# A change to a kernel

A Trainium2 kernel in Tile. Each change is traced through the code before it is run; then its result is given, and at the end why.

## The inputs

From the reference program:

~~~python
D_MODEL = 1024
BATCH = 1
SEQ = 256
DEPTH = 2
CHUNK = 64
Q_BLOCK = 128
ROPE_THETA = 10000.0
RMS_EPS = 1e-6
D_FF = 2816
DA_HEADS = 4
DA_HEAD_DIM = 64
DA_V_DIM = 2 * DA_HEAD_DIM
DA_WIDTH = DA_HEADS * DA_V_DIM
ML_HEADS = 4
ML_QK_DIM = 64
ML_V_DIM = 128
ML_WIDTH = ML_HEADS * ML_V_DIM
ML_CONV = 4
ML_QK_COLS = 2 * ML_HEADS * ML_QK_DIM
MIX_WIDTH = DA_WIDTH + ML_WIDTH
COLS = (DA_HEADS * 2 * DA_HEAD_DIM, DA_HEADS * 2 * DA_HEAD_DIM, DA_WIDTH,
        ML_QK_COLS, ML_WIDTH, ML_WIDTH, 2 * ML_HEADS)
SPLIT_IDX = tuple(int(s) for s in np.cumsum(COLS)[:-1])
IN_COLS = int(sum(COLS))
kernel_name = 'hybrid_diffattn_mlstm_macaron'
_drawn_inputs = setup_inputs
def setup_inputs(seed: int = 0) -> dict:
    key = jax.random.key(seed)
    ks = jax.random.split(key, 13)
    f32 = jnp.float32
    x = jax.random.normal(ks[0], (BATCH, SEQ, D_MODEL), f32)
    ffn_w_in = jax.random.normal(ks[1], (DEPTH, 2, D_MODEL, 2 * D_FF), f32) * D_MODEL ** -0.5
    ffn_w_out = jax.random.normal(ks[2], (DEPTH, 2, D_FF, D_MODEL), f32) * D_FF ** -0.5
    norm_gains = 1.0 + 0.05 * jax.random.normal(ks[3], (DEPTH, 6, D_MODEL), f32)
    mix_w_in = jax.random.normal(ks[4], (DEPTH, D_MODEL, IN_COLS), f32) * D_MODEL ** -0.5
    mix_w_out = jax.random.normal(ks[5], (DEPTH, MIX_WIDTH, D_MODEL), f32) * MIX_WIDTH ** -0.5
    da_lambda = 0.1 * jax.random.normal(ks[6], (DEPTH, 4, DA_HEAD_DIM), f32)
    da_subln_g = 1.0 + 0.05 * jax.random.normal(ks[7], (DEPTH, DA_V_DIM), f32)
    ml_conv_w = jax.random.normal(ks[8], (DEPTH, ML_CONV, ML_QK_COLS), f32) * ML_CONV ** -0.5
    ml_conv_b = 0.01 * jax.random.normal(ks[9], (DEPTH, ML_QK_COLS), f32)
    ml_gate_b = jnp.concatenate([
        0.1 * jax.random.normal(ks[10], (DEPTH, ML_HEADS), f32),
        jax.random.uniform(ks[11], (DEPTH, ML_HEADS), f32, minval=3.0, maxval=6.0)], axis=-1)
    ml_norm_g = 1.0 + 0.05 * jax.random.normal(ks[12], (DEPTH, ML_V_DIM), f32)
    return {'x': x, 'ffn_w_in': ffn_w_in, 'ffn_w_out': ffn_w_out, 'norm_gains': norm_gains,
            'mix_w_in': mix_w_in, 'mix_w_out': mix_w_out, 'da_lambda': da_lambda,
            'da_subln_g': da_subln_g, 'ml_conv_w': ml_conv_w, 'ml_conv_b': ml_conv_b,
            'ml_gate_b': ml_gate_b, 'ml_norm_g': ml_norm_g}
def setup_inputs(seed=0):
    import zlib
    import numpy as np
    out = dict(_drawn_inputs(seed))
    spreads = {}
    factors = {'ml_conv_b': 7.249}
    for name, (base, spread) in spreads.items():
        noise = np.random.default_rng([zlib.crc32(name.encode()), seed]).standard_normal(out[name].shape)
        drawn = base * np.exp(spread * noise) if base else spread * noise
        out[name] = __import__('jax').numpy.asarray(drawn.astype(out[name].dtype))
    for name, factor in factors.items():
        out[name] = (out[name] * factor).astype(out[name].dtype)
    return out
~~~

## The kernel

This version passes the check below. Parts that the changes do not touch are left out, as marked.

~~~python
import contextlib
import math
import numpy as np
import concourse.bass as bass
from concourse import mybir
F32 = mybir.dt.float32
F32R = mybir.dt.float32r
AF = mybir.ActivationFunctionType
ALU = mybir.AluOpType
AX = mybir.AxisListType
PSUM = bass.MemoryType.PSUM
P = 128
D = 1024
S = 256
NT = S // P
L = 2
DFF = 2816
NC_FF = DFF // 256
KT = D // P
CH = 64
# ... lines 21 to 26 stand in the diff
PIECES_MIX = 2 * len(MIX_GROUPS) + 4
PIECES_LAYER = 2 * PIECES_FFN + PIECES_MIX
C1 = (("wg", (L, KT, 8)), ("rope", (2, NT, 64)), ("convw", (L, 4, 4)), ("convb", (L, 4)),
      ("gda", (L,)), ("gml", (L,)), ("gateb", (L, 8)))
def _lam_init(l):
    return 0.8 - 0.6 * math.exp(-0.3 * l)
def _pack(inp):
# ... lines 34 to 39 left out
    def ffn(at, l, f):
# ... lines 41 to 46 left out
        for piece in order + [b[NC_FF - 1]]:
            w[at] = piece
            at += 1
    for l in range(L):
        at = l * PIECES_LAYER
        ffn(at, l, 0)
        at += PIECES_FFN
        for n, lo in enumerate(MIX_GROUPS):
# ... lines 55 to 71 left out
    rope = np.stack([np.concatenate([cos, cos], 1), np.concatenate([-sin, sin], 1)])
# ... lines 73 to 79 left out
    parts = {
        "wg": m_in[:, :, 3072:3080].reshape(L, KT, P, 8).transpose(2, 0, 1, 3),
        "rope": rope.reshape(2, NT, P, 64).transpose(2, 0, 1, 3),
        "convw": np.asarray(inp["ml_conv_w"]).reshape(L, 4, 4, P).transpose(3, 0, 2, 1),
        "convb": np.asarray(inp["ml_conv_b"]).reshape(L, 4, P).transpose(2, 0, 1),
        "gda": np.asarray(inp["da_subln_g"]).T,
        "gml": np.asarray(inp["ml_norm_g"]).T,
        "gateb": everywhere(inp["ml_gate_b"]),
    }
    arrays["c1"] = np.concatenate([parts[n].reshape(P, -1) for n, _ in C1], 1)
    arrays["mask"] = mask
    arrays["scan"] = np.ascontiguousarray(np.broadcast_to(scan.reshape(1, 512), (36, 512)))
    return arrays
class _Trunk:
    def __init__(self, tc, a, out, pools):
        self.tc, self.nc, self.a, self.out = tc, tc.nc, a, out
        self.const, self.wr, self.wl, self.wh, self.tr, self.k2, self.k4, self.ded, self.hp, self.sm, self.ps = pools
        self.piece_at = 0
        self.n = 0
        self.turns = []
        self.halves = 0
        self.lend = True
# ... lines 102 to 108 stand in the diff
        tag, bufs = self.TAGS.get(nm, ("k2", 4))
        return self.k2.tile(list(shape), dt, tag=tag, bufs=bufs, name=self.name(nm))
    def t4(self, nm, shape):
        return self.k4.tile(list(shape), F32, tag="k4", name=self.name(nm))
    def small(self, nm, shape, bufs=None):
        return self.sm.tile(list(shape), F32, tag=nm, name=self.name(nm))
    def junk_tile(self, n=512):
        return self.k2.tile([P, n], mybir.dt.bfloat16, tag="junk", bufs=2, name=self.name("junk"))
    def bank(self, tag, shape=(P, 512)):
        return self.ps.tile(list(shape), F32, tag=tag, name=self.name(tag))
    def bank_pin(self):
        return self.ps.tile([P, 512], F32, tag="pin", bufs=2, name=self.name("pin"))
    def bank_tr(self, shape=(P, 512)):
        return self.ps.tile(list(shape), F32, tag="ptr", bufs=2, name=self.name("ptr"))
    def bank_bk(self, shape=(P, 512)):
        return self.ps.tile(list(shape), F32, tag="bk", bufs=4, name=self.name("bk"))
    def constants(self):
        t = self.const.tile([P, P + L * 3 * KT], F32, name="c_0")
        self.nc.sync.dma_start(t, self.a["c0"])
        self.ident, self.gpre = t[:, 0:P], t[:, P:]
    def constants_mix(self):
# ... lines 130 to 132 left out
        at = 0
# ... lines 134 to 143 left out
        nc.gpsimd.tensor_scalar(self.gml, self.gml, 0.5, None, op0=ALU.mult)
        self.wgh = self.const.tile([P, L, KT, 8], F32R, name="c_wgh")
        self.wgl = self.const.tile([P, L, KT, 8], F32R, name="c_wgl")
        ia = nc.scalar.activation(self.wgh, self.wg, AF.Copy)
        iv = nc.vector.tensor_tensor(self.wgl, self.wg, self.wgh.bitcast(F32), op=ALU.subtract)
        mraw = self.t2("mraw", (P, P))
# ... lines 150 to 152 left out
        nc.scalar.activation(self.mask, mraw, AF.Copy)
        self.after(nc.scalar.activation(self.identr, self.ident, AF.Copy), [ia])
        lamv = self.t2("lamv", (P, L, 4, 64))
        self.after(nc.sync.dma_start(lamv.rearrange("p l a b -> p l (a b)"), a["lam"].partition_broadcast(P)), [self.load])
        prod = self.t2("lamp", (P, L, 2, 64))
        nc.vector.tensor_tensor(prod, lamv[:, :, 0::2, :], lamv[:, :, 1::2, :], op=ALU.mult)
        sums = self.const.tile([P, L, 2], F32, name="c_lams")
        nc.vector.tensor_reduce(sums, prod, axis=AX.X, op=ALU.add)
        self.lamsum = sums
        self.neglam = self.const.tile([P, L], F32, name="c_neglam")
        self.g2 = self.ded.tile([P, NT, 2, 2, 32], F32, name="g2")
        nc.gpsimd.memset(self.g2, 0.0)
# ... lines 165 to 182 stand in the diff
            self.tc.add_manual_dep(ins.ins, o.ins.name, mybir.DependencyInfo(
                mybir.DependencyClass.NoSync, mybir.DependencyReason.DATA), reason="turn")
    def table(self, name, last=None):
        self.loaded = self.nc.scalar.preload_act_table_set(name)
        self.after(self.loaded, self.users + ([last] if last else []))
        self.users = []
    def func(self, *args, **kw):
        i = self.nc.scalar.activation(*args, **kw)
        self.after(i, [self.loaded])
        self.users.append(i)
        return i
    def piece(self):
        parts = self.begin_piece()
        return [parts(), parts()]
    def begin_piece(self):
        nc, i = self.nc, self.piece_at
        self.piece_at += 1
        step = 1024
        if i in self.early:
            raw, step = self.early[i], 512
        else:
            raw = self.raw_tile(i)
            self.load = nc.sync.dma_start(raw.rearrange("p a b -> p (a b)"), self.a["w"][i])
        js = iter(range(2))
        def part():
            j = next(js)
            if self.lend and self.halves % 10 in (2, 5, 8):
                lo = self.k4.tile([P, 1024], F32R, tag="k4", name=f"wl_{i}_{j}")
                hi = self.k4.tile([P, 1024], F32R, tag="k4", name=f"wh_{i}_{j}")
            else:
                lo = self.wl.tile([P, 1024], F32R, tag="wl", name=f"wl_{i}_{j}")
                hi = self.wh.tile([P, 1024], F32R, tag="wh", name=f"wh_{i}_{j}")
            self.halves += 1
            turns = self.turns.pop(0) if self.turns else ()
            for c in range(0, 1024, step):
                cs = slice(c, c + step)
                ia = nc.scalar.activation(hi[:, cs], raw[:, j, cs], AF.Copy)
                self.cast = ia
                iv = nc.vector.tensor_tensor(lo[:, cs], raw[:, j, cs], hi[:, cs].bitcast(F32), op=ALU.subtract)
                for oa, ov in turns:
                    self.after(ia, [oa] if oa else [])
                    self.after(iv, [ov] if ov else [])
            return hi, lo
        return part
# ... lines 227 to 246 left out
        bank = self.bank_bk()
        for _ in range(n):
            self.nc.tensor.matmul(bank, self.zero[:, 0:P], self.zero, start=True, stop=True)
    @staticmethod
    def cols(piece, k):
        c = slice((k % 2) * 512, (k % 2) * 512 + 512)
        hi, lo = piece[k // 2]
        return hi[:, c], lo[:, c]
    def mm3(self, ps, xh, xl, wh, wl, start, stop):
        mm = self.nc.tensor.matmul
        mm(ps, xh, wh, start=start, stop=False)
        mm(ps, xh, wl, start=False, stop=False)
        mm(ps, xl, wh, start=False, stop=stop)
    def rsqrt(self, ss, width=1):
# ... lines 261 to 280 left out
        self.last = (ia, iv)
        return th, tl
    def rstd(self, t, after=None):
        ss = self.small("ss", (P, 2))
        for hf in range(2):
            ia = self.nc.scalar.activation(self.junk_tile(), self.x[t][:, hf * 512:hf * 512 + 512], AF.Square,
                                           scale=1.0 / 32, accum_out=ss[:, hf:hf + 1])
# ... lines 288 to 294 left out
    def load_gpost(self, gi):
        g = self.const.tile([P, D], F32, tag="gpost", bufs=1, name=self.name("gpost"))
        self.after(self.nc.sync.dma_start(g, self.a["gpost"][gi].partition_broadcast(P)), [self.load])
        return g
    def postnorm(self, t, po, g, half):
        nc, x = self.nc, self.x[t]
        ss = self.small("ssp", (P, 2))
        for hf in range(2):
            ia = nc.scalar.activation(self.junk_tile(), po[hf], AF.Square, scale=1.0 / (16 if half else 32),
                                      accum_out=ss[:, hf:hf + 1])
# ... lines 305 to 311 left out
    def run(self, phases):
        xT, r, last = [], [], []
# ... lines 314 to 318 left out
        for ph in range(phases):
# ... lines 320 to 323 left out
            for step in (self.ffn if half else self.mixer)(now, ph):
# ... lines 325 to 335 left out
                elif step == "next":
                    if ph + 1 < phases:
                        xT, r, last = [], [], []
# ... lines 339 to 359 left out
    def ffn_split(self, h):
# ... lines 361 to 364 left out
        hh = self.hp.tile([P, 2, P], F32R, tag="hh", name=self.name("hh"))
        hl = self.hp.tile([P, 2, P], F32R, tag="hl", name=self.name("hl"))
        nc.scalar.activation(hh, ptr, AF.Copy)
        nc.vector.tensor_tensor(hl, ptr, hh.bitcast(F32), op=ALU.subtract)
# ... lines 369 to 371 left out
    def ffn(self, pre, gi_post):
# ... lines 373 to 378 left out
        def out_part(c, t, h, wo):
            hh, hl = h[t]
# ... lines 381 to 385 left out
        if not xT:
            xT += [[], []]
            pins = [self.bank_bk() for _ in range(NT)]
            w0 = []
            with self.tc.manual_schedule(engines={mybir.EngineType.PE}):
                def products(t, kh, ks):
                    for k in ks:
                        if w0[kh][k // 2] is None:
                            w0[kh][k // 2] = parts[kh]()
                        xh, xl = xT[t][kh]
                        self.mm3(pins[t], xh[:, k, :], xl[:, k, :], *self.cols(w0[kh], k),
                                 start=kh == 0 and k == 0, stop=kh == 1 and k == 3)
# ... lines 398 to 415 left out
            begin = 1
        else:
# ... lines 418 to 443 left out
            begin = 2
        for c in range(begin, NC_FF):
            ws = [self.piece(), self.piece()]
# ... lines 447 to 450 left out
            pins = [self.bank_pin() for _ in range(NT)]
# ... lines 452 to 467 left out
        h[1] = self.ffn_evac(pins[1], r[1])
        for p in pend[1:]:
            out_part(p[0], 0, *p[1:])
        yield "done", po[0], g
        for p in pend[:-1]:
            out_part(p[0], 1, *p[1:])
        yield "next"
        out_part(pend[-1][0], 1, *pend[-1][1:])
        yield "done", po[1], g
    def mixer(self, pre, gi_post):
        m = _Mixer(self, pre, gi_post // 3)
        ws = [self.piece(), self.piece()]
        self.lend = False
        ws1 = [self.piece()]
        pins, pins1 = [self.bank_pin()], [self.bank_pin()]
        m.part(0, 0, pins[0], ws[0])
        m.part(0, 1, pins[0], ws[1])
        m.gate_part(0)
        m.conv_input(0, pins[0])
        yield "second"
# ... lines 488 to 538 stand in the diff
        def outp(t, part, hf):
            for k in range(4):
                yh, yl = m.yT[t][part]
                self.mm3(po[t][hf], yh[:, k, :], yl[:, k, :], *self.cols(ws[2 * part + k // 2], 2 * (k % 2) + hf),
                         start=part == 0 and k == 0, stop=part == 1 and k == 3)
        outp(0, 0, 0)
# ... lines 545 to 554 stand in the diff
        outp(1, 1, 1)
        yield "done", po[1], gpost
    def lambdas(self):
        nc = self.nc
        self.func(self.lamsum, self.lamsum, AF.Exp)
        for i in range(L):
            n = self.neglam[:, i:i + 1]
            nc.vector.tensor_tensor(n, self.lamsum[:, i, 1:2], self.lamsum[:, i, 0:1], op=ALU.subtract)
            nc.vector.tensor_scalar(n, n, -_lam_init(i), None, op0=ALU.add)
class _Mixer:
    def __init__(self, tr, pre, l):
# ... lines 566 to 610 stand in the diff
    def part_step(self, t, kh, k, pin, w):
        xh, xl = self.xT[t][kh]
        self.tr.mm3(pin, xh[:, k, :], xl[:, k, :], *self.tr.cols(w, k), start=kh == 0 and k == 0, stop=kh == 1 and k == 3)
    def transposed(self, a, tag="ptr"):
        ptr = self.tr.bank_tr((P, 4, P)) if tag == "ptr" else self.tr.bank_bk((P, 4, P))
        for b in range(4):
            self.T(ptr[:, b, :], a[:, b * P:(b + 1) * P], self.tr.ident)
        return ptr
    def hilo(self, ptr, gain):
        th = self.tr.tr.tile([P, 4, P], F32R, tag="th", name=self.tr.name("yh"))
        tl = self.tr.tr.tile([P, 4, P], F32R, tag="tl", name=self.tr.name("yl"))
        self.act(th, ptr, AF.Copy, scale=gain)
        self.stt(tl, ptr, gain, th.bitcast(F32), op0=ALU.mult, op1=ALU.subtract)
        return th, tl
    def conv_input(self, t, pin):
        tr = self.tr
# ... lines 627 to 656 stand in the diff
        if t == 0:
            self.pgt = tr.bank_bk((8, NT, P))
        for kt in range(KT):
            xh, xl = (v[:, kt % 4, :] for v in self.xT[t][kt // 4])
            wh, wl = tr.wgh[:, l, kt, :], tr.wgl[:, l, kt, :]
# ... lines 662 to 694 stand in the diff
        tt(u, ptg[:, 0, :], bc, op=ALU.subtract)
        self.act(tr.ul[0:4, :], u[0:4], AF.Copy)
        nc.vector.tensor_tensor_scan(cm, tr.scan[:, 1, :], u, 0.0, op0=ALU.add, op1=ALU.max)
        mp = self.mp = tr.small("mp", (36, 4))
        nc.vector.memset(mp[:, 0:1], 0.0)
# ... lines 700 to 705 stand in the diff
    def c4(ap):
        return ap.rearrange("p (c j) -> p c j", c=4)
# ... lines 708 to 717 stand in the diff
        self.eE.append(eE)
    def gate_decays(self):
        tr, tt, c4 = self.tr, self.tt, self.c4
        bc, u, M = (v[0:4] for v in (self.bc, self.u, self.M))
        ex = self.ex = tr.t4("ex", (4, 3, S))
        tt(c4(ex[:, 0, :]), self.mp[0:4].unsqueeze(2).broadcast_to([4, 4, CH]), c4(M), op=ALU.subtract)
        tt(c4(ex[:, 1, :]), c4(u), c4(M)[:, :, CH - 1:CH].broadcast_to([4, 4, CH]), op=ALU.subtract)
        self.stt(ex[:, 2, :], bc, -1.0, M, op0=ALU.mult, op1=ALU.subtract)
# ... lines 726 to 732 stand in the diff
        for pr in range(2):
            self.mm(pdb[:, pr, :], tr.hotp[:, pr, :], self.ex[:, 0, :], start=True, stop=True)
        ptn = tr.bank_bk((P, 2, NT, 4))
        for i in range(2):
            for t in range(NT):
# ... lines 738 to 746 stand in the diff
        self.kwn = []
        for t in range(NT):
            for pr in range(2):
                self.T(ptk[:, t, pr, :], self.kT[:, pr, t * P:(t + 1) * P], tr.ident)
        for t in range(NT):
            kw = tr.t2("kwn", (P, 4, 64))
            self.tt(kw, ptk[:, t].rearrange("p a (h d) -> p (a h) d", h=2),
                    self.wem[:, 0, t, :].unsqueeze(2).broadcast_to([P, 4, 64]), op=ALU.mult)
            self.kwn.append(kw)
    def intra_weights(self, t):
# ... lines 757 to 764 stand in the diff
        v = pin.rearrange("p (g d) -> p g d", g=8)
        a, b = tr.t2("ra"), tr.t2("rb")
        a8 = a.rearrange("p (g d) -> p g d", g=8)
        b8 = b.rearrange("p (g d) -> p g d", g=8)
        with tr.tc.high_priority():
            stt(a8, v, self.r[t], tr.rope[:, 0, t, :].unsqueeze(1).broadcast_to([P, 8, 64]),
# ... lines 771 to 778 stand in the diff
        if t == 0:
            self.qkT.append(self.tr.t4("qkT", (P, 4, S)))
        self.act(self.qkT[i][:, :, t * P:(t + 1) * P], self.transposed(self.rot[2 * i + t]), AF.Copy, scale=scale)
    def values_da(self, pin, t):
# ... lines 783 to 789 stand in the diff
        if h0 == 0:
            self.aT[t] = tr.t2(f"aT{t}", (P, t + 1, 4, P))
            self.mx = tr.small("mx", (P, 2, 4))
            self.lsum[t] = tr.small("lsum", (P, 2, 4))
        hs = slice(h0, h0 + nh)
        pcs = []
        for c in range(2):
            rows = slice(c * 64, c * 64 + 64)
            pc = tr.bank_bk((P, nh, nk))
            for h in range(nh):
                self.mm(pc[:, h, :], self.qkT[0][rows, h0 + h, t * P:(t + 1) * P], self.qkT[1][rows, h0 + h, 0:nk],
                        start=True, stop=True)
            nc.vector.memset(pc[0:64, :, nk - 64:nk], BIG)
            nc.vector.tensor_reduce(self.mx[:, c, hs], pc, axis=AX.X, op=ALU.max, negate=True)
            pcs.append(pc)
        if t:
            p = [tr.t2("p", (P, 2, nk)) for _ in range(nh)]
        else:
            ts = [tr.t2("p", (P, 2, 2, nk)) for _ in range(nh // 2)]
            p = [ts[h // 2][:, h % 2] for h in range(nh)]
        self.p[t, h0] = p
        for h in range(nh):
            for c in range(2):
                tr.func(p[h][:, c, :], pcs[c][:, h, :], AF.Exp, bias=self.mx[:, c, h0 + h:h0 + h + 1],
                                accum_out=self.lsum[t][:, c, h0 + h:h0 + h + 1])
        if (t, h0) == (1, 2):
            tr.table("silu_and_others")
    def combine(self, t, h0):
        tr, nc, l = self.tr, self.tr.nc, self.l
        nk, nh = P * (t + 1), 4 // (t + 1)
        hs = slice(h0, h0 + nh)
        lsum, aT = self.lsum[t], self.aT[t]
        c1 = tr.small("c1", (P, nh))
        nc.vector.reciprocal(c1, lsum[:, 1, hs])
        self.stt(c1, c1, tr.neglam[:, l:l + 1], lsum[:, 0, hs], op0=ALU.mult, op1=ALU.mult)
        ptr = tr.bank_tr((P, t + 1, nh, P))
        for h in range(nh):
            p = self.p[t, h0][h]
            self.stt(p[:, 0, :], p[:, 1, :], c1[:, h:h + 1], p[:, 0, :], op0=ALU.mult, op1=ALU.add)
            for kt in range(t + 1):
                self.T(ptr[:, kt, h, :], p[:, 0, kt * P:(kt + 1) * P], tr.ident)
        self.act(aT[:, :, hs, :], ptr, AF.Copy)
    def attend(self, t):
        tr, l = self.tr, self.l
        po = tr.bank_bk((P, 4, P))
        for h in range(4):
            for kt in range(t + 1):
                self.mm(po[:, h, :], self.aT[t][:, kt, h, :], self.vd[:, kt, h * P:(h + 1) * P],
                        start=kt == 0, stop=kt == t)
        ss = tr.small("ssa", (P, 4))
        for h in range(4):
            self.act(tr.junk_tile(P), po[:, h, :], AF.Square, scale=2.0 ** -3.5, accum_out=ss[:, h:h + 1])
        l2 = tr.small("l2", (P, 4))
        self.tt(l2, self.lsum[t][:, 0, :], self.lsum[t][:, 0, :], op=ALU.mult)
        self.stt(ss, l2, EPS, ss, op0=ALU.mult, op1=ALU.add)
        sc = tr.rsqrt(ss, 4)
        y = tr.t2("y", (P, 4, P))
        self.tt(y, po, sc.unsqueeze(2).broadcast_to([P, 4, P]), op=ALU.mult)
        self.y[t] = y
    def attended(self, t):
        y = self.transposed(self.y[t].rearrange("p h e -> p (h e)"))
# ... lines 851 to 858 stand in the diff
        pd = tr.bank_bk((P, 2, P + 1))
        for pr in range(2):
            for hh in range(2):
                mm(pd[hh * 64:hh * 64 + 64, pr, :], self.kwn[t][rows, 2 * pr + hh, :], vx[rows, t, 2 * pr + hh, :],
                   start=True, stop=True)
        Cn = tr.small("C", (P, 2, P + 1), 3)
        if c == 0:
            nc.vector.tensor_copy(Cn, pd)
        else:
# ... lines 868 to 888 stand in the diff
        rh = tr.small("rhalf", (P, 1))
# ... lines 890 to 896 stand in the diff
        num = self.numerators(t)
        ss = tr.small("ssm", (P, 4))
        dm = tr.small("dm", (P, 4))
        for h in range(4):
            act(tr.junk_tile(P), num[h // 2][:, h % 2, 0:P], AF.Square, scale=2.0 ** -3.5, accum_out=ss[:, h:h + 1])
        for pr in range(2):
            act(dm[:, 2 * pr:2 * pr + 2], num[pr][:, :, P], AF.Abs)
        tt(dm, dm, self.wem[:, 1, t, :], op=ALU.max)
        tt(dm, dm, dm, op=ALU.mult)
        self.stt(ss, dm, EPS, ss, op0=ALU.mult, op1=ALU.add)
        self.ts(ss, ss, 1e-37, 1e37, op0=ALU.max, op1=ALU.min)
        sc = tr.rsqrt(ss, 4)
        y = tr.t2("hn", (P, 4, P))
        for pr in range(2):
            tt(y[:, 2 * pr:2 * pr + 2, :], num[pr][:, :, 0:P],
# ... lines 912 to 921 stand in the diff
        def pool(name, bufs, **kw):
            return st.enter_context(tc.tile_pool(name=name, bufs=bufs, **kw))
        pools = (pool("const", 1), pool("wr", 3), pool("wl", 7), pool("wh", 7), pool("tr", 6), pool("k2", 10), pool("k4", 6),
                 pool("ded", 1), pool("hp", 4), pool("sm", 2), pool("ps", 1, space=PSUM))
        tr = _Trunk(tc, a, out, pools)
        tr.x = [tr.const.tile([P, D], F32, name=f"x{t}") for t in range(NT)]
        tr.early = {}
        tr.start()
        tr.users = []
        tr.table("silu_and_others")
        tr.half = tr.const.tile([P, 16], F32, name="c_half")
# ... lines 933 to 948 left out
~~~

## The check

Each version is built for the chip and then run in the instruction-level simulator with its race detector on. The run must end, and the outputs must be finite and agree with the reference within bounds. A version can fail by a data race, a semaphore race, a deadlock, NaN or inf, wrong values, a read of memory that it has not written, or a refusal by the build. The simulator fills memory that was never written with NaN and refuses most reads of bytes that still belong to an earlier tile. Tile gives a tile its slot at its first write; tiles of one tag take their slots in the order in which the code first writes them, while other ready work may be reordered; a deadlock over slots is found when the kernel is built. The race detector takes semaphore waits and drains, with what follows from them, as order. Queue order serves between TensorE's matmuls and transposes, except in the row-tile case below; on another engine it does not order a compute instruction's write after an earlier compute instruction's read, whatever the distance. It also counts as data races, when nothing orders them, two engines on one PSUM bank and 32-partition quadrant, reads included; two matmuls from different row tiles of one tiling mode into one bank and quadrant; and two Pool instructions in which different Q7 cores both read or both write the same 16 partitions, the cores being counted from each operand's start partition. A wait on an engine's compute instruction covers its earlier compute instructions. Most reads of SBUF or PSUM bytes last written under another tensor's name are refused, padding included.

## Change 1, to the kernel above

~~~diff
--- before.py
+++ after.py
@@ -21,6 +21,8 @@
 EPS = 1e-6
 BIG = -1.0e30
 DEFER = 3
+AHEAD = 0
+AT = (0, 1, 3, 5, 6, 8, 10, 12, 13, 14, 14, 15, 22, 25, 28, 29, 30, 31, 37, 40, 42, 45, 49, 50, 51, 52, 54, 55, 57, 58, 61, 66, 70, 73, 77)
 WARM = 6
 PIECES_FFN = 3 * NC_FF
 MIX_GROUPS = (1536, 0, 512, 2048, 1024, 2560)
@@ -102,7 +104,7 @@
     def name(self, s):
         self.n += 1
         return f"{s}_{self.n}"
-    TAGS = {"kT": ("kT", 1), "kwn": ("kwn", 2), "aT0": ("aT0", 1), "aT1": ("aT1", 1)}
+    TAGS = {"kwn": ("kwn", 2), "aT0": ("aT0", 1), "aT1": ("aT1", 1)}
     for _n in ("nat", "ra", "rb", "tmp", "y", "so", "xg"):
         TAGS[_n] = ("ev", 4)
     def t2(self, nm, shape=(P, 512), dt=F32):
@@ -165,18 +167,17 @@
         self.ul = self.ded.tile([36, S], F32, name="ul")
         nc.gpsimd.memset(self.ul, 0.0)
         nc.gpsimd.memset(self.ul[32:36], 1.0)
-        self.md = self.ded.tile([36, 4, P], F32, name="md")
+        self.md = self.ded.tile([36, NT, 4, P], F32, name="md")
         nc.gpsimd.memset(self.md, 0.0)
-        nc.gpsimd.tensor_copy(self.md[0:4], self.ident[0:4, 0:4].unsqueeze(2).broadcast_to([4, 4, P]))
+        for t in range(NT):
+            nc.gpsimd.tensor_copy(self.md[0:4, t], self.ident[0:4, 0:4].unsqueeze(2).broadcast_to([4, 4, P]))
         self.hotp = self.const.tile([4, 2, P], F32, name="c_hotp")
         hot = self.ident[0:4, 0:4].unsqueeze(2).broadcast_to([4, 4, 64])
         self.after(nc.vector.tensor_copy(self.hotp.rearrange("p a (b d) -> p (a b) d", b=2), hot), [iv])
-        self.qz = self.ded.tile([P, 2, 2, S], F32, name="qz")
-        self.qd = self.ded.tile([P, 2, 2, S], F32, name="qd")
+        self.qk = self.ded.tile([P, 4, S], F32, name="qk")
+        self.qd = self.ded.tile([P, 2, S], F32, name="qd")
         self.vx = self.ded.tile([P, NT, 4, P + 1], F32, name="vx")
         self.wt = self.ded.tile([P, 2, 512], F32, name="wt")
-        nc.gpsimd.memset(self.qz, 0.0)
-        nc.gpsimd.memset(self.qd, 0.0)
         nc.gpsimd.memset(self.vx, 1.0)
     def after(self, ins, others):
         for o in others:
@@ -488,51 +489,11 @@
         m.part(0, 0, pins1[0], ws1[0])
         m.conv_input_t(0)
         pins.append(self.bank_pin())
+        ws1.append(self.piece())
         m.gate_part(1)
-        for k in range(8):
-            if k == 3:
-                m.gate_inputs()
-            m.part_step(1, k // 4, k % 4, pins[1], ws[k // 4])
-        m.conv_input(1, pins[1])
-        def products():
-            ws1.append(self.piece())
-            pins1.append(self.bank_pin())
-            m.evacs.append([])
-            for k in range(4):
-                m.part_step(0, 1, k, pins1[0], ws1[1])
-                if k < 3:
-                    yield
-            m.rope(pins1[0], 0)
-            yield
-            for k in range(8):
-                m.part_step(1, k // 4, k % 4, pins1[1], ws1[k // 4])
-                if k < 7:
-                    yield
-            m.rope(pins1[1], 1)
-            yield
-            for evac in (m.rope, m.values_ml, m.values_da, m.output_gate):
-                self.turns = [[], m.evacs[-2], m.evacs[-2], m.evacs[-2]]
-                w = [self.piece(), self.piece()]
-                m.evacs.append([])
-                pins = [self.bank_pin() for _ in range(NT)]
-                for kh in range(2):
-                    for t in range(NT):
-                        for k in range(4):
-                            m.part_step(t, kh, k, pins[t], w[kh])
-                            if k == 3 and kh == 1:
-                                evac(pins[t], t)
-                            yield
-        steps = products()
-        done = 0
-        for at, stage in m.stages():
-            for _ in range(at - done):
-                next(steps)
-            done = max(done, at)
-            stage()
-            if stage == m.state_end:
-                gpost = self.load_gpost(gi_post)
-        for _ in steps:
-            pass
+        gpost = []
+        m.traverse(self, pins[1], ws, pins1, ws1, lambda: gpost.append(self.load_gpost(gi_post)))
+        gpost = gpost[0]
         self.lend = True
         ws = [self.piece() for _ in range(4)]
         po = [[self.bank_bk() for _ in range(2)] for _ in range(NT)]
@@ -545,10 +506,10 @@
         m.outputs_ml(0)
         outp(0, 0, 1)
         outp(0, 1, 0)
+        m.outputs_ml(1)
         outp(0, 1, 1)
         yield "done", po[0], gpost
         outp(1, 0, 0)
-        m.outputs_ml(1)
         outp(1, 0, 1)
         yield "next"
         outp(1, 1, 0)
@@ -566,45 +527,99 @@
         self.tr, self.l = tr, l
         self.xT, self.r = pre
         self.yT = [[None, None] for _ in range(NT)]
-        self.evacs = []
+        self.conved = None
         self.rot, self.qkT, self.so, self.C, self.p = [], [], [], [None], {}
         self.aT, self.lsum, self.hn, self.y = [None] * NT, [None] * NT, [None] * NT, [None] * NT
         nc = tr.nc
         self.T, self.mm, self.act = nc.tensor.transpose, nc.tensor.matmul, nc.scalar.activation
         self.stt, self.tt = nc.vector.scalar_tensor_tensor, nc.vector.tensor_tensor
         self.ts = nc.vector.tensor_scalar
+    def traverse(self, tr, pin, ws, pins1, ws1, load_gpost):
+        steps = [(lambda k=k: self.part_step(1, k // 4, k % 4, pin, ws[k // 4])) for k in range(8)]
+        late = {8: [lambda: self.conv_input(1, pin)]}
+        def group(evac, pieces, pins, skip=()):
+            for kh in range(2):
+                for t in range(NT):
+                    for k in range(4):
+                        if (kh, t) not in skip:
+                            steps.append(lambda t=t, kh=kh, k=k: self.part_step(t, kh, k, pins(t), pieces[kh]))
+                    if kh == 1:
+                        late.setdefault(len(steps), []).append(lambda t=t: evac(pins(t), t))
+        def new_bank():
+            banks = {}
+            def get(t):
+                if t not in banks:
+                    banks[t] = tr.bank_pin()
+                return banks[t]
+            return get
+        b1 = {0: pins1[0]}
+        def pin1(t):
+            if t not in b1:
+                b1[t] = tr.bank_pin()
+            return b1[t]
+        group(self.rope, ws1, pin1, skip=((0, 0),))
+        casts = []
+        for evac in (self.rope, self.values_ml, self.values_da, self.output_gate):
+            at = len(steps)
+            pieces = [[None, None], [None, None]]
+            for kh in range(2):
+                begin = []
+                for j in range(2):
+                    def cast(kh=kh, j=j, pieces=pieces, begin=begin):
+                        if not begin:
+                            begin.append(tr.begin_piece())
+                        pieces[kh][j] = begin[0]()
+                    casts.append((at + 8 * kh + 2 * j, cast))
+            group(evac, pieces, new_bank())
+        stages = {}
+        for at, stage in self.stages():
+            stages.setdefault(at, []).append(stage)
+        stages.setdefault(50, []).append(load_gpost)
+        for s in range(len(steps) + 1):
+            while casts and casts[0][0] <= s + AHEAD:
+                casts.pop(0)[1]()
+            for f in late.get(s, []) + stages.get(s, []):
+                f()
+            if s < len(steps):
+                steps[s]()
     def stages(self):
-        return (
-            (0, self.gate_rows),
-            (2, lambda: self.conv_input_t(1)),
-            (2, self.conv),
-            (7, lambda: self.gate_exps(0)),
-            (9, lambda: self.gate_exps(1)),
-            (9, self.gate_decays),
-            (10, lambda: self.roped(0, 0, 0.125)),
-            (17, lambda: self.intra_weights(0)),
-            (18, lambda: self.intra_weights(1)),
-            (18, lambda: self.roped(0, 1, 0.125)),
-            (20, self.weighted_qk),
-            (29, lambda: self.roped(1, 0, 1.0)),
-            (32, lambda: self.scores(0, 0)),
-            (34, lambda: self.roped(1, 1, 1.0)),
-            (37, lambda: self.scores(1, 0)),
-            (41, lambda: self.combine(0, 0)),
-            (42, lambda: self.scores(1, 2)),
-            (43, lambda: self.state(0)),
-            (44, lambda: self.state(1)),
-            (46, lambda: self.combine(1, 0)),
-            (47, lambda: self.state(2)),
-            (48, self.state_end),
-            (50, lambda: self.combine(1, 2)),
-            (51, lambda: self.normed_ml(0)),
-            (54, lambda: self.normed_ml(1)),
-            (58, lambda: self.attend(0)),
-            (62, lambda: self.attend(1)),
-            (65, lambda: self.attended(0)),
-            (69, lambda: self.attended(1)),
-        )
+        return zip(AT, (
+            self.gate_copy,
+            self.gate_inputs,
+            self.gate_logs,
+            self.gate_log_f,
+            self.gate_rows,
+            self.gate_chain,
+            lambda: self.conv_input_t(1),
+            lambda: self.conv((2, 3)),
+            lambda: self.gate_exps(0),
+            lambda: self.gate_exps(1),
+            self.gate_decays,
+            lambda: self.conv((0, 1)),
+            lambda: self.roped(0, 0, 0.125),
+            self.conv_silu,
+            lambda: self.intra_weights(0),
+            lambda: self.intra_weights(1),
+            lambda: self.roped(0, 1, 0.125),
+            self.weighted_qk,
+            lambda: self.roped(1, 0, 1.0),
+            lambda: self.scores(0, 0),
+            lambda: self.roped(1, 1, 1.0),
+            lambda: self.scores(1, 0),
+            lambda: self.combine(0, 0),
+            lambda: self.scores(1, 2),
+            lambda: self.state(0),
+            lambda: self.state(1),
+            lambda: self.combine(1, 0),
+            lambda: self.normed_ml(0),
+            lambda: self.state(2),
+            lambda: self.combine(1, 2),
+            lambda: self.normed_ml(1),
+            lambda: self.attend(0),
+            lambda: self.attend(1),
+            lambda: self.attended(0),
+            lambda: self.attended(1),
+        ))
     def part(self, t, kh, pin, w):
         for k in range(4):
             self.part_step(t, kh, k, pin, w)
@@ -627,30 +642,27 @@
         if t == 0:
             self.xpad = tr.t4("xpad", (P, 4, S + 3))
             tr.nc.gpsimd.memset(self.xpad[:, :, 0:3], 0.0)
-            self.evacs.append([])
         nat = tr.t2("nat")
         with tr.tc.high_priority():
-            self.evacs[-1].append((self.act(nat, pin, AF.Copy, scale=self.r[t]), None))
+            self.act(nat, pin, AF.Copy, scale=self.r[t])
         self.nat = nat
     def conv_input_t(self, t):
         self.act(self.xpad[:, :, 3 + t * P:3 + (t + 1) * P], self.transposed(self.nat), AF.Copy)
-    def conv(self):
+    def conv(self, blocks):
         tr, l = self.tr, self.l
-        conv = tr.t4("conv", (P, 4, S))
-        for b in range(4):
+        if self.conved is None:
+            self.conved = tr.t4("conv", (P, 4, S))
+        conv = self.conved
+        for b in blocks:
             self.act(conv[:, b, :], self.xpad[:, b, 0:S], AF.Identity, scale=tr.convw[:, l, b, 0:1],
                      bias=tr.convb[:, l, b:b + 1])
             for j in range(1, 4):
                 self.stt(conv[:, b, :], self.xpad[:, b, j:j + S], tr.convw[:, l, b, j:j + 1], conv[:, b, :],
                          op0=ALU.mult, op1=ALU.add)
-        self.conved = conv
     def conv_silu(self):
         tr, conv = self.tr, self.conved
-        self.kT = tr.t2("kT", (P, 2, S))
-        tr.func(self.kT, conv[:, 2:4, :], AF.Silu)
-        for hh in range(2):
-            rows = slice(hh * 64, hh * 64 + 64)
-            tr.func(tr.qz[rows, :, hh, :], conv[rows, 0:2, :], AF.Silu)
+        tr.func(tr.qk, conv, AF.Silu)
+        self.q, self.kT = tr.qk[:, 0:2, :], tr.qk[:, 2:4, :]
         tr.table("exp_and_others")
     def gate_part(self, t):
         tr, l, mm = self.tr, self.l, self.mm
@@ -662,33 +674,38 @@
             mm(self.pgt[:, t, :], wh, xh, start=kt == 0, stop=False)
             mm(self.pgt[:, t, :], wh, xl, start=False, stop=False)
             mm(self.pgt[:, t, :], wl, xh, start=False, stop=kt == KT - 1)
+    def gate_copy(self):
+        self.gT = self.tr.t2("gT", (8, NT, P))
+        self.tr.table("natural_log_exp_and_others", self.act(self.gT, self.pgt, AF.Copy))
     def gate_inputs(self):
-        tr, l = self.tr, self.l
-        gT = tr.t2("gT", (8, NT, P))
-        tr.table("natural_log_exp_and_others", self.act(gT, self.pgt, AF.Copy))
+        tr, l, gT = self.tr, self.l, self.gT
         pg = tr.bank_bk((P, NT, 8))
         self.gn = tr.small("gn", (P, NT, 8))
         for t in range(NT):
             self.T(pg[:, t, :], gT[:, t, :], tr.ident[0:8, 0:8])
         for t in range(NT):
             self.stt(self.gn[:, t, :], pg[:, t, :], self.r[t], tr.gateb[:, l, :], op0=ALU.mult, op1=ALU.add)
-        gn, g2 = self.gn, tr.g2
-        lg = tr.small("lg", (P, NT, 4))
+        for a in range(2):
+            tr.nc.gpsimd.tensor_copy(tr.g2[:, :, 0, a, 0:4], self.gn[:, :, 0:4])
+    def gate_logs(self):
+        tr, gn = self.tr, self.gn
+        lg = self.lg = tr.small("lg", (P, NT, 4))
         self.stt(lg, gn[:, :, 4:8], -1.0, gn[:, :, 4:8], op0=ALU.mult, op1=ALU.min)
         tr.func(lg, lg, AF.Exp)
         tr.func(lg, lg, AF.Ln, bias=1.0)
-        for a in range(2):
-            tr.nc.gpsimd.tensor_copy(g2[:, :, 0, a, 0:4], gn[:, :, 0:4])
-            self.stt(g2[:, :, 1, a, 0:4], gn[:, :, 4:8], 0.0, lg, op0=ALU.min, op1=ALU.subtract)
         if self.l == 0:
             tr.lambdas()
+    def gate_log_f(self):
+        for a in range(2):
+            self.stt(self.tr.g2[:, :, 1, a, 0:4], self.gn[:, :, 4:8], 0.0, self.lg, op0=ALU.min, op1=ALU.subtract)
     def gate_rows(self):
-        tr, nc, stt, tt, T = self.tr, self.tr.nc, self.stt, self.tt, self.T
-        g2 = tr.g2
-        ptg = tr.bank_bk((36, 2, S))
+        tr, T, g2 = self.tr, self.T, self.tr.g2
+        ptg = self.ptg = tr.bank_bk((36, 2, S))
         for i in (1, 0):
             for t in range(NT):
                 T(ptg[:, i, t * P:(t + 1) * P], g2[:, t, i].rearrange("p a b -> p (a b)")[:, 0:36], tr.ident)
+    def gate_chain(self):
+        tr, nc, stt, tt, ptg = self.tr, self.tr.nc, self.stt, self.tt, self.ptg
         gt = tr.t4("gt", (36, 4, S))
         bc, u, cm, M = (gt[:, i, :] for i in range(4))
         nc.vector.tensor_tensor_scan(bc, tr.scan[:, 0, :], ptg[:, 1, :], 0.0, op0=ALU.mult, op1=ALU.add)
@@ -700,6 +717,9 @@
         nc.vector.tensor_tensor_scan(mp[:, 1:4], self.c4(cm)[:, 0:3, CH - 1], self.c4(bc)[:, 0:3, CH - 1], 0.0,
                                      op0=ALU.max, op1=ALU.add)
         tt(self.c4(M), self.c4(cm), mp.unsqueeze(2).broadcast_to([36, 4, CH]), op=ALU.max)
+        for t in range(NT):
+            stt(tr.md[32:36, t], M[32:36, t * P:(t + 1) * P].unsqueeze(1).broadcast_to([4, 4, P]), -1.0,
+                             tr.ident[32:36, 32:36].unsqueeze(2).broadcast_to([4, 4, P]), op0=ALU.mult, op1=ALU.mult)
         self.bc, self.u, self.M = bc, u, M
         self.eE = []
     @staticmethod
@@ -708,10 +728,8 @@
     def gate_exps(self, t):
         tr = self.tr
         cols = slice(t * P, t * P + P)
-        self.stt(tr.md[32:36], self.M[32:36, cols].unsqueeze(1).broadcast_to([4, 4, P]), -1.0,
-                 tr.ident[32:36, 32:36].unsqueeze(2).broadcast_to([4, 4, P]), op0=ALU.mult, op1=ALU.mult)
         pe = tr.bank_bk()
-        self.mm(pe, tr.ul[:, cols], tr.md.rearrange("p h j -> p (h j)"), start=True, stop=False)
+        self.mm(pe, tr.ul[:, cols], tr.md[:, t].rearrange("p h j -> p (h j)"), start=True, stop=False)
         self.mm(pe, tr.identr, tr.mask.unsqueeze(1).broadcast_to([P, 4, P]), start=False, stop=True)
         eE = tr.t2("eE")
         tr.func(eE, pe, AF.Exp)
@@ -726,7 +744,6 @@
         tr.func(ex, ex, AF.Exp)
         tr.table("silu_and_others")
         tr.nc.vector.memset(ex[:, 0, 0:CH], 0.0)
-        self.conv_silu()
     def weighted_qk(self):
         tr, nc = self.tr, self.tr.nc
         pdb = tr.bank_bk((P, 2, S))
@@ -738,9 +755,7 @@
                 self.T(ptn[:, i, t, :], self.ex[:, 1 + i, t * P:(t + 1) * P], tr.ident[0:4, 0:4])
         self.wem = tr.small("wem", (P, 2, NT, 4))
         nc.vector.tensor_copy(self.wem, ptn)
-        for hh in range(2):
-            rows = slice(hh * 64, hh * 64 + 64)
-            self.stt(tr.qd[rows, :, hh, :], tr.qz[rows, :, hh, :], 0.125, pdb[rows], op0=ALU.mult, op1=ALU.mult)
+        self.stt(tr.qd, self.q, 0.125, pdb, op0=ALU.mult, op1=ALU.mult)
         self.dcy = tr.small("dcy", (P, 2, 4))
         nc.vector.tensor_copy(self.dcy, pdb.rearrange("p a (c j) -> p a c j", c=4)[:, :, :, CH - 1])
         ptk = tr.bank_bk((P, NT, 2, P))
@@ -757,8 +772,9 @@
         tr, mm = self.tr, self.mm
         cols = slice(t * P, t * P + P)
         pss = tr.bank_bk((P, 4, P))
-        for pr in range(2):
-            mm(pss[:, 2 * pr:2 * pr + 2, :], self.kT[:, pr, cols], tr.qz[:, pr, :, cols], start=True, stop=True)
+        for h in range(4):
+            rows = slice(h % 2 * 64, h % 2 * 64 + 64)
+            mm(pss[:, h, :], self.kT[rows, h // 2, cols], self.q[rows, h // 2, cols], start=True, stop=True)
         self.stt(tr.wt[:, t, :], pss.rearrange("p h j -> p (h j)"), 0.125, self.eE[t], op0=ALU.mult, op1=ALU.mult)
     def rope(self, pin, t):
         tr, stt = self.tr, self.stt
@@ -771,8 +787,7 @@
                 op0=ALU.mult, op1=ALU.mult)
             for lo, hi in ((0, 32), (32, 0)):
                 sn = tr.rope[:, 1, t, lo:lo + 32].unsqueeze(1).broadcast_to([P, 8, 32])
-                last = stt(b8[:, :, lo:lo + 32], v[:, :, hi:hi + 32], self.r[t], sn, op0=ALU.mult, op1=ALU.mult)
-            self.evacs[-1].append((None, last))
+                stt(b8[:, :, lo:lo + 32], v[:, :, hi:hi + 32], self.r[t], sn, op0=ALU.mult, op1=ALU.mult)
             self.tt(a, a, b, op=ALU.add)
         self.rot.append(a)
     def roped(self, i, t, scale):
@@ -783,7 +798,7 @@
         if t == 0:
             self.vd = self.tr.t4("vd", (P, NT, 512))
         with self.tr.tc.high_priority():
-            self.evacs[-1].append((self.act(self.vd[:, t, :], pin, AF.Copy, scale=self.r[t]), None))
+            self.act(self.vd[:, t, :], pin, AF.Copy, scale=self.r[t])
     def scores(self, t, h0):
         tr, nc = self.tr, self.tr.nc
         nk, nh = P * (t + 1), 4 // (t + 1)
@@ -851,8 +866,8 @@
         self.yT[t][0] = self.hilo(y, self.tr.gda[:, self.l:self.l + 1])
     def values_ml(self, pin, t):
         with self.tr.tc.high_priority():
-            self.evacs[-1].append((self.act(self.tr.vx[:, t, :, 0:P], pin.rearrange("p (h e) -> p h e", h=4),
-                                            AF.Copy, scale=self.r[t]), None))
+            self.act(self.tr.vx[:, t, :, 0:P], pin.rearrange("p (h e) -> p h e", h=4),
+                                            AF.Copy, scale=self.r[t])
     def state(self, c):
         tr, nc, mm, vx, C = self.tr, self.tr.nc, self.mm, self.tr.vx, self.C
         t, rows = c // 2, slice((c % 2) * 64, (c % 2) * 64 + 64)
@@ -868,21 +883,19 @@
             for pr in range(2):
                 self.stt(Cn[:, pr, :], C[c][:, pr, :], self.dcy[:, pr, c:c + 1], pd[:, pr, :], op0=ALU.mult, op1=ALU.add)
         C.append(Cn)
-    def state_end(self):
-        pass
     def numerators(self, t):
         tr, mm, vx, C = self.tr, self.mm, self.tr.vx, self.C
         num = [tr.bank_bk((P, 2, P + 1)) for _ in range(2)]
         for pr in range(2):
             for hh in range(2):
-                h = 2 * pr + hh
+                h, rows = 2 * pr + hh, slice(hh * 64, hh * 64 + 64)
                 mm(num[pr][:, hh, :], tr.wt[:, t, h * P:(h + 1) * P], vx[:, t, h, :], start=True, stop=False)
                 if t == 0:
-                    mm(num[pr][:, hh, :], tr.qd[:, pr, hh, 0:P], C[1][:, pr, :], start=False, stop=True)
+                    mm(num[pr][:, hh, :], tr.qd[rows, pr, 0:P], C[1][rows, pr, :], start=False, stop=True)
                 else:
                     for c in (2, 3):
-                        mm(num[pr][(c - 2) * 64:(c - 1) * 64, hh, :], tr.qd[:, pr, hh, c * CH:(c + 1) * CH],
-                           C[c][:, pr, :], start=False, stop=True)
+                        mm(num[pr][(c - 2) * 64:(c - 1) * 64, hh, :], tr.qd[rows, pr, c * CH:(c + 1) * CH],
+                           C[c][rows, pr, :], start=False, stop=True)
         return num
     def output_gate(self, pin, t):
         tr = self.tr
@@ -890,7 +903,8 @@
         self.ts(rh, self.r[t], 0.5, None, op0=ALU.mult)
         so = tr.t2("so", (P, 4, P))
         with tr.tc.high_priority():
-            self.evacs[-1].append((tr.func(so.rearrange("p h e -> p (h e)"), pin, AF.Tanh, scale=rh), None))
+            tr.func(so.rearrange("p h e -> p (h e)"), pin, AF.Tanh, scale=rh)
+        self.stt(so, so, 1.0, self.hn[t], op0=ALU.add, op1=ALU.mult)
         self.so.append(so)
     def normed_ml(self, t):
         tr, act, tt = self.tr, self.act, self.tt
@@ -912,10 +926,8 @@
                sc[:, 2 * pr:2 * pr + 2].unsqueeze(2).broadcast_to([P, 2, P]), op=ALU.mult)
         self.hn[t] = y
     def outputs_ml(self, t):
-        tr, l = self.tr, self.l
-        y = tr.t2("y", (P, 4, P))
-        self.stt(y, self.so[t], 1.0, self.hn[t], op0=ALU.add, op1=ALU.mult)
-        self.yT[t][1] = self.hilo(self.transposed(y.rearrange("p h e -> p (h e)")), tr.gml[:, l:l + 1])
+        y = self.transposed(self.so[t].rearrange("p h e -> p (h e)"))
+        self.yT[t][1] = self.hilo(y, self.tr.gml[:, self.l:self.l + 1])
 def _trunk(tc, a, out, phases=3 * L):
     nc = tc.nc
     with contextlib.ExitStack() as st:
~~~

### Trace

1. The hunks in order.
 - Constants `AHEAD`, `AT` are added. The tag `kT` goes.
 - `md` becomes [36, NT, 4, P]. `qz` and zero-filled `qd` [P,2,2,S] become `qk` [P,4,S] and `qd` [P,2,S], without memsets.
 - The mixer body: the second `ws1` piece is cast early; `products` and `stages` become `traverse` with step-indexed callbacks; `outputs_ml(1)` moves up.
 - `evacs` and `turns` ordering goes. `conv` is split; `conv_silu` is one call.
 - The gate code is split into `gate_copy`, `gate_inputs`, `gate_logs`, `gate_log_f`, `gate_rows`, `gate_chain`. `md` rows 32..35 are filled in `gate_chain`.
 - `intra_weights` and `numerators` use 64-partition `rows` slices instead of zero-padded 128-partition operands.
 - `output_gate` multiplies by `hn[t]`; `outputs_ml` transposes `so[t]`.

2. Do the step numbers line up? `steps` holds 8, then the first rope group with (0,0) skipped adds 12, giving 20. Its evacuations are at 8+4+4=16 and 20. The next groups start at 20, 36, 52, 68 and end at 84, with evacuations at 32/36, 48/52, 64/68, 80/84. `stages()` lists 35 callables and `AT` holds 35 numbers, so `zip` drops nothing.

3. Producers before consumers:
 - `roped(0,0)` at 22 and `roped(0,1)` at 30 follow 16 and 20.
 - `roped(1,0)` at 37 and `roped(1,1)` at 42 follow 32 and 36.
 - `state(0)` at 51 reads `vx[:,0]`, written at 48; `state(2)` at 57 reads t=1, written at 52.
 - `attend(0)` at 66 follows 64; `attend(1)` at 70 follows 68.
 - `normed_ml` at 55 and 61 sets `hn` before `output_gate` at 80 and 84 reads it.
 - `normed_ml(0)` needs C[1], appended at 51; `normed_ml(1)` needs C[2], C[3], appended at 52 and 57.
 
 Late entries run ahead of stages at an equal index, and conv input 1 (step 8) also precedes `conv_input_t(1)` at 10.

4. Are the weight halves cast before their products? For a group at `at`, casts fall at at, at+2, at+8, at+10. Step at+2 is k=2 of t=0 and needs half 1, popped by `casts[0][0] <= s + AHEAD` before `steps[s]()`. kh=1 begins at at+8. The last group, at=68, has casts 68, 70, 76, 78. Both `begin` and `pieces` are bound as defaults, so closures do not mix. All in order.

5. Could the early `ws1.append(self.piece())` run out of wl slots? Any four consecutive halves contain one with `halves % 10 in (2, 5, 8)`: even 9,0,1,2 includes 2. So `ws` takes at most 3 of 7 slots and the two `ws1` pieces 4, which makes 7. The ring holds them.

6. Activation tables. `gate_copy` loads natural_log_exp; `gate_logs` uses Exp and Ln. `gate_exps` uses Exp before `gate_decays` loads silu at 14. `conv_silu` at 25 uses Silu, then loads exp for the scores at 40. Functions match their sets.

7. New reads of `qk` and `qd`. `tr.func(tr.qk, conv, AF.Silu)` writes all of [P,4,S] once both `conv` calls (12, 15) have filled blocks 2,3 and 0,1. The `stt(tr.qd, self.q, 0.125, pdb, ...)` writes all of [P,2,S] and takes one PSUM input. Losing the memsets leaves no unwritten bytes. `md[0:4, t]` is written by the tensor_copy per t and rows 32..35 in `gate_chain`, the rest by memset.

8. Now `intra_weights`. The old form was
 `mm(pss[:, 2*pr:2*pr+2, :], self.kT[:, pr, cols], tr.qz[:, pr, :, cols])`, contraction over all 128 partitions, with zeros masking the other head. The new one is
 `rows = slice(h % 2 * 64, h % 2 * 64 + 64)`
 `mm(pss[:, h, :], self.kT[rows, h // 2, cols], self.q[rows, h // 2, cols], start=True, stop=True)`.
 By hand: h=0 has partitions 0..63, h=1 64..127, h=2 0..63, h=3 64..127. The Trainium skill's TensorE page takes the row position from the operands' start partition, so h=0 sits on row tile 0 and h=1 on row tile 64, both K=64, M=128: one tiling mode.

9. Where do they write? `pss = tr.bank_bk((P, 4, P))` is 4·128·4 = 2048 bytes, exactly one bank. h=0 writes bytes 0..511 and h=1 bytes 512..1023 of that same bank, on all 128 partitions and so all four quadrants. Disjoint columns do not help, because the collision is per bank and quadrant.

10. Does anything order h=0 against h=1? They are adjacent in the loop, both on TensorE, with no read by another engine between them. The operands `qk` were written long before. The Trainium skill's PSUM page says two TensorE writes from different row tiles of one tiling mode into one bank and quadrant raise the collision, and software has to synchronise them. Queue order does not serve across row tiles, and the bank dependency tracking gives two TensorE instructions only that order. No wait is printed here. The pairs h=1/h=2 and h=2/h=3 repeat it, at 28 and at 29.

11. Is the same pattern used safely elsewhere? `scores` also slices rows by `c * 64`, but allocates `pc = tr.bank_bk((P, nh, nk))` inside the c loop, one bank per row tile. `state(c)` keeps one `rows` for all its matmuls into `pd` and varies only the column tile. Both avoid what step 8 does.

12. `numerators`, t=0: `num[pr]` takes 2·129·4 = 1032 bytes, one bank. hh=0 accumulates from `tr.qd[rows, pr, 0:P]` with rows 0..63, hh=1 with rows 64..127, into that bank. A 128-row matmul stands between them, so whether these are ordered is less plain. For t=1 the same alternation occurs with 64-partition outputs. It is a second possible fault, and later.

13. `output_gate` writes `so` by Tanh on ScalarE, then the VectorE `stt` reads it; the tile dependency covers that. The dropped `evacs` links only shaped the schedule. `outputs_ml(1)` reads `so[1]`, set at step 84, before the mixer's output products.

14. Weighing: schedule indices, slots, tables and initialisation hold. The first fault met is in `intra_weights(0)` of the first mixer layer: adjacent matmuls of row tiles 0 and 64 into the single bank of `pss`. It depends on no scheduling choice, since TensorE gets both without a wait. The build has no evident reason to refuse, and the values would be right in the simulator, so the race detector is expected to report a data race.

Verdict before the run: it fails with a data race (chance of passing: 5 in 100).

### Result

The version failed with a data race.

~~~text
PsumBankConflict: PSUM bank conflict (core 0): PE WRITE(bk_241_2068) and the earlier PE WRITE(bk_241_2068) both use PSUM bank 3, partitions 0-31, and nothing orders them: the earlier instruction is PE instruction #1077 and engine PE is only synchronized with PE instructions through #1048. PSUM collision: two Tensor Engine matmuls from different row tiles (stationary operands at SBUF partitions 0 and 64, tiling mode 64x128) write the same PSUM bank quadrant (partitions 0-127 and 0-127) without ordering. The PE array runs different row tiles of one tiling mode concurrently; on trn2 this is NRT error 1004 (PSUM_COLLISION) at 4 or more fp32 columns per matmul and silently wrong sums at 1-2 columns.
Prior Instruction I-2069 :  PE Matmult wait:S[Activation_49]>=172 out=[dt.float32@bk_241_2068_set:[[512, 128], [1, 128]]] in=[dt.float32@qk_591_set:[[1024, 64], [1, 128]], dt.float32@qk_591_set+512:[[1024, 64], [1, 128]]] start_tensor_calc=True stop_tensor_calc=True tile_size=(64, 128) tile_position=(0, 0) 
Current Instruction I-2070 :  PE Matmult out=[dt.float32@bk_241_2068_set+128:[[512, 128], [1, 128]]] in=[dt.float32@qk_591_set+65536:[[1024, 64], [1, 128]], dt.float32@qk_591_set+66048:[[1024, 64], [1, 128]]] start_tensor_calc=True stop_tensor_calc=True tile_size=(64, 128) tile_position=(64, 0) 
~~~

## Trying a fix

Steps 8 to 10 hold: I-2069 is h=0 at tile_position (0, 0), I-2070 h=1 at (64, 0), both in pss, here bk_241_2068 in bank 3. Here each 64-row row tile gets its own bank; step 12's num[pr] mixes the same row tiles and is regrouped too.

~~~diff
--- before.py
+++ after.py
@@ -772,9 +772,12 @@
         tr, mm = self.tr, self.mm
         cols = slice(t * P, t * P + P)
-        pss = tr.bank_bk((P, 4, P))
+        pss = [tr.bank_bk((P, 2, P)) for _ in range(2)]
         for h in range(4):
             rows = slice(h % 2 * 64, h % 2 * 64 + 64)
-            mm(pss[:, h, :], self.kT[rows, h // 2, cols], self.q[rows, h // 2, cols], start=True, stop=True)
-        self.stt(tr.wt[:, t, :], pss.rearrange("p h j -> p (h j)"), 0.125, self.eE[t], op0=ALU.mult, op1=ALU.mult)
+            mm(pss[h % 2][:, h // 2, :], self.kT[rows, h // 2, cols], self.q[rows, h // 2, cols], start=True, stop=True)
+        wt = tr.wt[:, t, :].rearrange("p (h j) -> p h j", h=4)
+        eE = self.eE[t].rearrange("p (h j) -> p h j", h=4)
+        for hh in range(2):
+            self.stt(wt[:, hh::2, :], pss[hh], 0.125, eE[:, hh::2, :], op0=ALU.mult, op1=ALU.mult)
     def rope(self, pin, t):
         tr, stt = self.tr, self.stt
@@ -890,10 +893,10 @@
             for hh in range(2):
                 h, rows = 2 * pr + hh, slice(hh * 64, hh * 64 + 64)
-                mm(num[pr][:, hh, :], tr.wt[:, t, h * P:(h + 1) * P], vx[:, t, h, :], start=True, stop=False)
+                mm(num[hh][:, pr, :], tr.wt[:, t, h * P:(h + 1) * P], vx[:, t, h, :], start=True, stop=False)
                 if t == 0:
-                    mm(num[pr][:, hh, :], tr.qd[rows, pr, 0:P], C[1][rows, pr, :], start=False, stop=True)
+                    mm(num[hh][:, pr, :], tr.qd[rows, pr, 0:P], C[1][rows, pr, :], start=False, stop=True)
                 else:
                     for c in (2, 3):
-                        mm(num[pr][(c - 2) * 64:(c - 1) * 64, hh, :], tr.qd[rows, pr, c * CH:(c + 1) * CH],
+                        mm(num[hh][(c - 2) * 64:(c - 1) * 64, pr, :], tr.qd[rows, pr, c * CH:(c + 1) * CH],
                            C[c][rows, pr, :], start=False, stop=True)
         return num
@@ -913,7 +916,7 @@
         dm = tr.small("dm", (P, 4))
         for h in range(4):
-            act(tr.junk_tile(P), num[h // 2][:, h % 2, 0:P], AF.Square, scale=2.0 ** -3.5, accum_out=ss[:, h:h + 1])
-        for pr in range(2):
-            act(dm[:, 2 * pr:2 * pr + 2], num[pr][:, :, P], AF.Abs)
+            act(tr.junk_tile(P), num[h % 2][:, h // 2, 0:P], AF.Square, scale=2.0 ** -3.5, accum_out=ss[:, h:h + 1])
+        for hh in range(2):
+            act(dm[:, hh::2], num[hh][:, :, P], AF.Abs)
         tt(dm, dm, self.wem[:, 1, t, :], op=ALU.max)
         tt(dm, dm, dm, op=ALU.mult)
@@ -922,7 +925,7 @@
         sc = tr.rsqrt(ss, 4)
         y = tr.t2("hn", (P, 4, P))
-        for pr in range(2):
-            tt(y[:, 2 * pr:2 * pr + 2, :], num[pr][:, :, 0:P],
-               sc[:, 2 * pr:2 * pr + 2].unsqueeze(2).broadcast_to([P, 2, P]), op=ALU.mult)
+        for hh in range(2):
+            tt(y[:, hh::2, :], num[hh][:, :, 0:P],
+               sc[:, hh::2].unsqueeze(2).broadcast_to([P, 2, P]), op=ALU.mult)
         self.hn[t] = y
     def outputs_ml(self, t):
~~~

Each bank now receives 64-row products from one row tile only: even heads in one, odd heads in the other, with strided `hh::2` slices restoring head order. Each intra_weights call takes 2 of the 4 bk slots instead of 1, and its own VectorE reads free them, so no slot deadlock is expected. numerators keeps two banks and finishes each head before the next start. The remaining risk is a later fault hidden by the first, such as wrong values from the reordered schedule. Chance of passing: 85 in 100.

The patched version passed the check.

The run confirms that the patched version has no unordered row-tile pair on one bank; it was not run on a chip. The patch cures the fault and keeps the 64-row slices. It gives up the single product bank and single `wt` multiplication per `intra_weights` call: two banks and two strided multiplications replace them. `numerators` still uses two banks, but no run tested its regrouping alone, so its need is not proven.

## Why change 1 failed

The rule that decides the case is on the Trainium skill's PSUM page: TensorE writes from different row tiles of one tiling mode may not share a bank and quadrant unless software orders them, even in disjoint columns. Before the change, full-height operands gave these matmuls a single row tile, and zeros in `qz` masked the other head.

The fault would also count on a chip: each matmul has 128 fp32 columns, and the page gives error 1004 from 4 columns up. This kernel was not run on a chip.

The trace in hindsight. The trace's forecast of a data race was right, and steps 8 to 10 decided it. The recount agrees: 35 callables and 35 entries, evacuations at 16, 20, 32, 36 and on to 84, and 3 + 4 = 7 slots. Step 14's claim that the simulator values would be right was not run for the failing version. Step 12's doubt about `numerators` stays open there, since the run stopped earlier. In the patched version `num[hh]` keeps rows 0–63 and 64–127 in separate banks. Whether the 128-row matmul between them would order them was not run.

To carry over. When zero-padded full-height matmul operands become slices of 32 or 64 partitions, list the start partition and PSUM bank of each matmul, and check that different row tiles of one tiling mode, here 0 and 64, never write one bank and quadrant without a wait or an explicit drain.
